# A change to a kernel

A Trainium2 kernel in Tile. Each change is traced through the code before it is run; then its result is given, and at the end why.

## The inputs

From the reference program:

~~~python
D_MODEL = 1024
BATCH = 1
SEQ = 512
DEPTH = 2
CHUNK = 64
Q_BLOCK = 128
MEM_LEN = 256
N_MIXERS = 2
ROPE_THETA = 500000.0
LN_EPS = 1e-5
DEEPNORM_ALPHA = (2.0 * DEPTH) ** 0.25
DEEPNORM_BETA = (8.0 * DEPTH) ** -0.25
DIFF_HEADS = 8
DIFF_HEAD_DIM = 64
DIFF_ROPE_DIM = DIFF_HEAD_DIM // 4
MLA_HEADS = 8
MLA_Q_RANK = 256
MLA_KV_RANK = 256
MLA_ROPE_DIM = 32
MLA_NOPE_DIM = 96
MLA_V_DIM = 128
IDX_HEADS = 16
IDX_DIM = 64
IDX_ROPE_DIM = IDX_DIM // 4
IDX_TOPK_MAX = 256
MEM_HEADS = 4
MEM_HEAD_DIM = D_MODEL // MEM_HEADS
N_GROUPS = 4
EXPERTS_PER_GROUP = 4
N_EXPERTS = N_GROUPS * EXPERTS_PER_GROUP
EXPERT_TOP_K = 2
EXPERT_FF = 512
N_DIFF_LAYERS = (DEPTH + 1) // 2
N_DSA_LAYERS = DEPTH // 2
kernel_name = "hybrid_diff_dsa_hmoe_deepnorm_encoder"
~~~

The reference program's inputs, by name, type and shape:

~~~text
x: float32 [1, 512, 1024]
mem: float32 [1, 256, 1024]
positions: int32 [1, 512]
a_w_in: float32 [1, 1024, 3072]
a_lambda: float32 [1, 4, 64]
a_subln_g: float32 [1, 128]
a_w_out: float32 [1, 1024, 1024]
b_w_in: float32 [1, 1024, 624]
b_q_norm_g: float32 [1, 256]
b_kv_norm_g: float32 [1, 256]
b_w_uq: float32 [1, 256, 1024]
b_w_qidx: float32 [1, 256, 1024]
b_w_uk: float32 [1, 8, 256, 96]
b_w_uv: float32 [1, 8, 256, 128]
b_w_out: float32 [1, 1024, 1024]
mem_w_kv: float32 [1024, 2048]
xa_w_q: float32 [2, 1024, 1024]
xa_w_out: float32 [2, 1024, 1024]
moe_w_group: float32 [2, 1024, 4]
moe_b_group: float32 [2, 4]
moe_w_expert: float32 [2, 1024, 16]
moe_b_expert: float32 [2, 16]
moe_w_gate: float32 [2, 16, 1024, 512]
moe_w_up: float32 [2, 16, 1024, 512]
moe_w_down: float32 [2, 16, 512, 1024]
ln_g: float32 [2, 3, 1024]
ln_b: float32 [2, 3, 1024]
~~~

## The kernel

This version passes the check below. Parts that the changes do not touch are left out, as marked.

~~~python
import math
import re
from contextlib import ExitStack
import numpy as np
import concourse.bass as bass
import concourse.tile as tile
from concourse import mybir
from concourse._compat import with_exitstack
from concourse.masks import make_identity
F32 = mybir.dt.float32
F32R = mybir.dt.float32r
F16 = mybir.dt.float16
BF16 = mybir.dt.bfloat16
I32 = mybir.dt.int32
AF = mybir.ActivationFunctionType
ALU = mybir.AluOpType
AX = mybir.AxisListType
ENG = mybir.EngineType
P = 128
D = 1024
S = 512
NT = S // P
MEM = 256
NE = 16
CHUNK = 64
EPS = 1e-5
ALPHA = (2.0 * 2) ** 0.25
NEG = -1.0e30
TOPK = 128
CAP = 128
NONE = 600
BIG = 4096.0
NX = 6
S0 = 2
DBL = (5, 11)
HP = 400
FILL = [["q2"], ["v1", "q3"], ["q4", "T"], ["v2", "q5"], ["m0", "q6"], ["v3", "q7"], ["m1", "m2"], ["m3"]]
NFIRST = 2
RING = 6
RAWS = 5
LNO = ("A0 A1 C0 A2 R01 H0 A3 T0 P0 R14 C1 H1 Wr T1 p0 P1 C2 F0 H2 T2 p1 P2 E0 C3 F1 H3 T3 p2 P3 Q0 E1 p3",
       "A0 A1 C0 A2 R02 C1 A3 H0 H1 C2 R24 C3 H2 H3")
DSA = ("F2 E2 q0 q1 F3 E3 q2 s0 s1 q3 s2 s3 u0 u1 u2 u3 "
       "k0 k1 k2 k3 k4 k5 k6 k7 v0 v1 v2 v3 x1 a0 x2 a1 x3 a2 a3")
SCT = 4
WB = 6
RB = 3
TWO_PI = 2.0 * math.pi
C1 = 6.28125
C2 = float(np.float32(np.round((TWO_PI - C1) * 2.0 ** 19) / 2.0 ** 19))
C3 = float(np.float32(TWO_PI - C1 - C2))
RMAGIC = 1.5 * 2.0 ** 23
PI_IN = 3.1415925
IF_ENG = [ENG.PE, ENG.DVE, ENG.Activation, ENG.Pool, ENG.SP]
@with_exitstack
def encoder(ctx: ExitStack, tc: tile.TileContext, I, out):
    nc = tc.nc
    const = ctx.enter_context(tc.tile_pool(name="const", bufs=1))
    sb = ctx.enter_context(tc.tile_pool(name="sb", bufs=2))
    ps = ctx.enter_context(tc.tile_pool(name="ps", bufs=2, space=bass.MemoryType.PSUM))
    dr = ctx.enter_context(tc.tile_pool(name="dr", bufs=1, space=bass.MemoryType.DRAM))
    def mm(name):
        return ps.tile([P, 512], F32, tag="mm", name=name, bufs=2)
    def tp(name):
        return ps.tile([P, 512], F32, tag="tp", name=name, bufs=2)
    def sc2(name):
        return ps.tile([P, 1024], F32, tag="sc", name=name, bufs=2)
    BUFS = dict(a=3, b=2, c=2, d=2, e=2, f=2, g=2)
    def t4(tag, name, shape=None, dtype=F32):
        return sb.tile(shape or [P, 1024], dtype, tag=tag, name=name, bufs=BUFS[tag])
    def t2(tag, name, shape=None, dtype=F32):
        return sb.tile(shape or [P, 512], dtype, tag=tag, name=name, bufs=BUFS[tag])
    def act8(name, shape, dtype=F32R):
        return sb.tile(shape, dtype, tag="act", name=name, bufs=8)
    def w8(name, shape, dtype=F32R):
        return sb.tile(shape, dtype, tag="W", name=name, bufs=WB)
    def r8(name, shape):
        return sb.tile(shape, F32, tag="R", name=name, bufs=RB)
    class Tall:
        def __init__(self, name, dtype=F32R):
            self.t = [act8(f"{name}{q}", [P, 4, S], dtype) for q in range(2)]
        def __call__(self, k, c=slice(0, S)):
            return self.t[k // 4][:, k % 4, c]
    def small(name, shape, dtype=F32, bufs=2):
        return sb.tile(shape, dtype, tag="_" + re.sub(r"\d+", "", name), name=name, bufs=bufs)
    ctx.enter_context(tc.manual_schedule(engines={ENG.SP, ENG.Pool}))
    ident = const.tile([P, P], F32, name="ident")
    make_identity(nc, ident)
    junk = const.tile([P, 1024], BF16, name="junk")
    iota = sb.tile([P, P], F32, tag="e", name="iotaw", bufs=BUFS["e"])
    nc.gpsimd.iota(iota, pattern=[[1, P]], base=0, channel_multiplier=0, allow_small_or_imprecise_dtypes=True)
    iota16 = const.tile([P, P], F16, name="iota16")
    nc.vector.tensor_copy(iota16, iota)
    pidx = const.tile([P, 1], F32, name="pidx")
    nc.gpsimd.iota(pidx, pattern=[[0, 1]], base=0, channel_multiplier=1, allow_small_or_imprecise_dtypes=True)
    tokm = const.tile([P, NT], F16, name="tokm")
    tokf = const.tile([P, NT], F32, name="tokf")
    for t in range(NT):
        nc.vector.tensor_scalar(tokf[:, t:t + 1], pidx, float(t * P - NONE), None, op0=ALU.add)
    nc.vector.tensor_copy(tokm, tokf)
    tokp = const.tile([P, NT, 3], F32, name="tokp")
    for t in range(NT):
        nc.vector.tensor_copy(tokp[:, t, 0:1], pidx)
        nc.vector.memset(tokp[:, t, 1:2], float(t * P - NONE))
        nc.vector.memset(tokp[:, t, 2:3], 0.0)
    tri = const.tile([P, P], BF16, name="tri")
    nc.vector.tensor_scalar(tri, iota, pidx, None, op0=ALU.is_gt)
    iota_w = iota
    iota = const.tile([P, NE], F32, name="iota")
    nc.vector.tensor_copy(iota, iota_w[:, 0:NE])
    ones_b = const.tile([P, P], BF16, name="ones_b")
    nc.vector.memset(ones_b, 1.0)
    emb = const.tile([64, P], F32R, name="emb")
    nc.vector.tensor_copy(emb[0:32, :], ident[0:32, :])
    nc.vector.tensor_copy(emb[32:64, 0:32], ident[32:64, 32:64])
    nc.vector.tensor_copy(emb[32:64, 32:], ident[32:64, 0:32].unsqueeze(1).to_broadcast([32, 3, 32]))
    posi = const.tile([P, NT], I32, name="posi")
    nc.gpsimd.dma_start(posi, I["positions"].rearrange("o (t p) -> p (o t)", p=P))
    CS = const.tile([P, NT, 32], F32, name="CS")
    SN = const.tile([P, NT, 32], F32, name="SN")
    CSD = const.tile([P, NT, 16], F32, name="CSD")
    SND = const.tile([P, NT, 16], F32, name="SND")
    def rope_tables():
        fr = const.tile([P, 16], F32, name="fr")
        freqs = (np.float64(500000.0) ** (-np.arange(16, dtype=np.float64) / 16.0)).astype(np.float32)
        for i in range(16):
            nc.gpsimd.memset(fr[:, i:i + 1], float(freqs[i]))
        posf = const.tile([P, NT], F32, name="posf")
        nc.vector.tensor_copy(posf, posi)
        ang = small("ang", [P, NT, 16], bufs=1)
        nc.vector.tensor_tensor(ang, posf.unsqueeze(2).to_broadcast([P, NT, 16]),
                                fr.unsqueeze(1).to_broadcast([P, NT, 16]), op=ALU.mult)
        kk = small("kk", [P, NT, 16], bufs=1)
        for m in (256.0, 1.0):
# ... lines 135 to 165 left out
    def wsplit(raw, hi, lo, scale=None, chunks=1):
        if scale is None:
            n = raw.shape[1] // chunks
            for c in (slice(j * n, j * n + n) for j in range(chunks)):
                nc.scalar.activation(hi[:, c], raw[:, c], AF.Copy)
                nc.vector.tensor_tensor(lo[:, c], raw[:, c], hi[:, c].bitcast(F32), op=ALU.subtract)
        elif not callable(scale):
            n = raw.shape[1] // 2
            for c in (slice(0, n), slice(n, 2 * n)):
                nc.scalar.activation(hi[:, c], raw[:, c], AF.Copy, scale=scale)
                nc.vector.scalar_tensor_tensor(lo[:, c], raw[:, c], scale, hi[:, c].bitcast(F32),
                                               op0=ALU.mult, op1=ALU.subtract)
        else:
            for k in range(raw.shape[1]):
                nc.scalar.activation(hi[:, k], raw[:, k], AF.Copy, scale=scale(k))
                nc.vector.scalar_tensor_tensor(lo[:, k], raw[:, k], scale(k), hi[:, k].bitcast(F32),
                                               op0=ALU.mult, op1=ALU.subtract)
        return hi, lo
    class Stream:
        def __init__(self):
            self.units, self.raw, self.n = [], {}, 0
        def add(self, name, src, shape=(P, 8, 256), scale=None, alloc=w8, depth=RB, raw=r8):
            loads = src if callable(src) else (lambda raw: [(raw, src)])
            self.units.append((name, loads, list(shape), scale, alloc, depth, raw))
        def ahead(self, depth, q=nc.sync):
            for m in range(self.n, min(self.n + depth, len(self.units))):
                if m not in self.raw:
                    nm, loads, shape, _, _, _, raw = self.units[m]
                    self.raw[m] = raw(f"{nm}r", shape)
                    for sl, src in loads(self.raw[m]):
                        q.dma_start(sl, src)
        def get(self, name, chunks=1):
            n = self.n
            nm, _, shape, scale, alloc, depth, _ = self.units[n]
            assert nm == name, (nm, name)
            self.ahead(1)
            W = wsplit(self.raw[n], alloc(name + "h", shape), alloc(name + "l", shape), scale, chunks)
            self.n += 1
            self.ahead(depth)
            return W
    U = Stream()
    def ts(t):
        return slice(t * P, (t + 1) * P)
    def mm3(o, terms, first=True, last=True):
        n = len(terms)
        for i, (lh, ll, rh, rl) in enumerate(terms):
            nc.tensor.matmul(o, lh, rh, start=first and i == 0, stop=False)
            nc.tensor.matmul(o, lh, rl, start=False, stop=False)
            nc.tensor.matmul(o, ll, rh, start=False, stop=last and i == n - 1)
    def split_evac(hi, lo, src):
        nc.scalar.activation(hi, src, AF.Copy)
        nc.vector.tensor_sub(lo, src, hi.bitcast(F32))
    def to_T(src, hT, t, name, halves=False):
# ... lines 219 to 223 left out
        for k in range(8):
            nc.tensor.transpose(pts[k // 4][:, ts(k % 4)], src[:, ts(k)], ident)
        c = slice(t * P, (t + 1) * P)
        for q in range(2):
            vq = pts[q].rearrange("p (k n) -> p k n", k=4)
            if len(hT) == 2:
                split_evac(hT[0].t[q][:, :, c], hT[1].t[q][:, :, c], vq)
            elif q == 0:
                nc.scalar.activation(hT[0].t[q][:, :, c], vq, AF.Copy)
            else:
                nc.vector.tensor_copy(hT[0].t[q][:, :, c], vq)
    def rope(dst, src, cs, sn, n, half, name):
        c = cs.unsqueeze(1).to_broadcast([P, n, 2 * half])
        t1 = small("rpa", [P, n, 2 * half], bufs=1)
        t2 = small("rpb", [P, n, 2 * half], bufs=1)
        nc.vector.tensor_tensor(t1, src, c, op=ALU.mult)
        nc.vector.tensor_tensor(t2[:, :, 0:half], src[:, :, half:],
                                sn[:, 0:half].unsqueeze(1).to_broadcast([P, n, half]), op=ALU.mult)
        nc.vector.tensor_tensor(t2[:, :, half:], src[:, :, 0:half],
                                sn[:, half:].unsqueeze(1).to_broadcast([P, n, half]), op=ALU.mult)
        nc.vector.tensor_tensor(dst, t1, t2, op=ALU.add)
    def load_gb(i, j, q=nc.gpsimd):
        g = t4("a", f"g{i}{j}")
        q.dma_start(g, I["ln_g"][i, j].partition_broadcast(P))
        b = t4("a", f"b{i}{j}")
        q.dma_start(b, I["ln_b"][i, j].partition_broadcast(P))
        return g, b
    def ln_stats(hx, sums, name, eps=EPS):
        nmu = small(name + "m", [P, 1])
        if len(sums) == 2:
            nc.vector.tensor_scalar(nmu, sums[0], sums[1], -1.0 / D, op0=ALU.add, op1=ALU.mult)
        else:
            nc.vector.tensor_scalar(nmu, sums[0], -1.0 / D, None, op0=ALU.mult)
        ss = small(name + "s", [P, 1])
        nc.scalar.activation(junk, hx, AF.Square, bias=nmu, accum_out=ss)
        return nmu, rsqrt(ss, 1, name, 1.0 / D, eps)
    def ln_scale(hx, nmu, gb):
        nc.vector.scalar_tensor_tensor(hx, hx, nmu, gb[0], op0=ALU.add, op1=ALU.mult)
    last_shift = [None]
    def ln_shift(hx, rstd, gb):
        last_shift[0] = nc.vector.scalar_tensor_tensor(hx, hx, rstd, gb[1], op0=ALU.mult, op1=ALU.add)
    def proj_part(o, oT, W, t, ks, last=False):
        mm3(o, [(oT[0](k, ts(t)), oT[1](k, ts(t)),
                 W[k // 4][0][:, k % 4, :], W[k // 4][1][:, k % 4, :]) for k in ks], ks[0] == 0, last)
    def out_proj(oT, src, ij, name, after, R=None, pre=None, begun=None):
# ... lines 269 to 271 left out
        for hf in range(2):
            early = begun if begun and hf == 0 else None
            W = early[0] if early else [U.get(f"{name}w{hf}{q}") for q in range(2)]
            for t in range(NT):
# ... lines 276 to 288 left out
                if hf == 1:
# ... lines 290 to 295 left out
                    if pre:
                        pre(t)
    def reload(src, name, tags="abcd", q=nc.gpsimd, t0=0):
        hx = []
        for t, tag in enumerate(tags, t0):
            x = t4(tag, f"{name}{t}")
            q.dma_start(x, src[ts(t), :])
            hx.append(x)
        return hx
    def diff_attention(x_ap):
# ... lines 306 to 323 left out
        nlam = const.tile([P, 1], F32, name="nlam")
# ... lines 325 to 330 left out
        QAB = [act8(f"qab{b}", [P, 4, S]) for b in range(2)]
        kS = {}
        vs = {}
        def qk_proj(h):
            W = U.get(f"wqk{h}") if h else W0
# ... lines 336 to 379 left out
        def v_proj(g):
            W = U.get(f"wv{g}")
            vs[g] = t4("b", f"V{g}", [P, NT, 256])
            for th in range(2):
                pv = mm(f"pv{g}{th}")
                for u in range(2):
                    c = ts(2 * th + u)
                    mm3(pv[:, u * 256:(u + 1) * 256],
                        [(hT[0](k, c), hT[1](k, c), W[0][:, k, :], W[1][:, k, :]) for k in range(8)])
                nc.any.tensor_copy(vs[g][:, 2 * th:2 * th + 2, :], pv.rearrange("p (u n) -> p u n", u=2))
        def finish(h):
            og, ssq = ogs.pop(h)
            rstd = rsqrt(ssq, NT, f"rms{h}", 1.0 / P, EPS)
            nc.vector.tensor_tensor(og, og, rstd.unsqueeze(2).to_broadcast([P, NT, P]), op=ALU.mult)
            pt = tp(f"oT{h}")
            for t in range(NT):
                nc.tensor.transpose(pt[:, ts(t)], og[:, t, :], ident)
            if h > 5:
                split_evac(oT[0](h), oT[1](h), pt)
            else:
                nc.any.tensor_copy(oF(h), pt)
        def attend(h):
            V = vs[h // 2][:, :, ts(h % 2)]
# ... lines 403 to 464 left out
    mk_d = dr.tile([4, P, 2, MEM], F32, name="mk_d")
    mv_d = dr.tile([4, P, 2, MEM], F32, name="mv_d")
    memT = []
    def mem_T():
        mh = w8("memTh", [P, 8, MEM])
        ml = w8("memTl", [P, 8, MEM])
        for u in range(2):
            mt = t4("d", f"mem{u}")
            nc.sync.dma_start(mt, I["mem"][0, u * P:(u + 1) * P, :])
            pt = sc2(f"mT{u}")
            for k in range(8):
                nc.tensor.transpose(pt[:, k * P:(k + 1) * P], mt[:, k * P:(k + 1) * P], ident)
            v = pt.rearrange("p (k n) -> p k n", k=8)
            split_evac(mh[:, :, ts(u)], ml[:, :, ts(u)], v)
        memT.extend([mh, ml])
    def mem_kv(h):
        mh, ml = memT
        W = U.get(f"mwk{h}")
# ... lines 483 to 490 left out
        W = U.get(f"mwv{h}")
# ... lines 492 to 499 left out
    def mem_attention(i, hT):
        oT = (Tall(f"xoTh{i}"), Tall(f"xoTl{i}"))
        Qs = {}
        def q_proj(h):
            nm = f"{i}{h}"
            W = U.get(f"xwq{nm}")
            Q = Qs[h] = t4("a", f"xQ{nm}", [P, 2, S])
# ... lines 507 to 518 left out
        KV, PR, PT = {}, {}, {}
        def scores(h):
            nm = f"{i}{h}"
            Q = Qs[h]
# ... lines 523 to 540 left out
        def turn(h):
            nm = f"{i}{h}"
            p_ = PR.pop(h)
            pt = sc2(f"xpT{nm}")
            for kt in range(2):
                for t in range(NT):
                    j = kt * NT + t
                    nc.tensor.transpose(pt[:, j * P:(j + 1) * P], p_[:, t, kt * P:(kt + 1) * P], ident)
            pT = PT[h] = t4("d", f"xpTs{nm}", [P, 2, S])
            pf = pT.rearrange("p a n -> p (a n)")
            nc.scalar.activation(pf[:, 0:512], pt[:, 0:512], AF.Copy)
            nc.vector.tensor_copy(pf[:, 512:1024], pt[:, 512:1024])
        def mix(h):
            nm = f"{i}{h}"
            kv, pT = KV.pop(h), PT.pop(h)
            for dt in range(2):
                o = tp(f"xo{nm}{dt}")
                for kt in range(2):
                    nc.tensor.matmul(o, kv[:, 1, kt, dt * P:(dt + 1) * P], pT[:, kt, :], start=kt == 0, stop=kt == 1)
                split_evac(oT[0](2 * h + dt), oT[1](2 * h + dt), o)
        with tc.manual_schedule(engines={ENG.PE}):
# ... lines 562 to 572 left out
            W = [U.get(f"xp{i}w0{kh}") for kh in range(2)]
# ... lines 574 to 585 left out
    h_d = dr.tile([S, D], F32, name="h_d")
    acc_d = dr.tile([S, D], F32, name="acc_d")
    def router_load(i):
        wr = t2("f", f"wr{i}", [P, 8, 20])
        nc.sync.dma_start(wr[:, :, 0:4], I["moe_w_group"][i].rearrange("(k p) n -> p k n", p=P))
        nc.sync.dma_start(wr[:, :, 4:20], I["moe_w_expert"][i].rearrange("(k p) n -> p k n", p=P))
        br = small(f"br{i}", [P, 20])
        nc.sync.dma_start(br[:, 0:4], I["moe_b_group"][i].partition_broadcast(P))
        nc.sync.dma_start(br[:, 4:20], I["moe_b_expert"][i].partition_broadcast(P))
        gc = small(f"gc{i}", [P, 2, 8])
        nc.sync.dma_start(gc[:, 0], I["ln_g"][i, 1].rearrange("(k p) -> p k", p=P))
        nc.sync.dma_start(gc[:, 1], I["ln_b"][i, 1].rearrange("(k p) -> p k", p=P))
        return wr, br, gc
# ... lines 599 to 625 left out
    def router_logits(R, t, stats):
        lg, rc = R["lg"][:, t, :], R["c"]
        nc.vector.scalar_tensor_tensor(lg, rc[:, 0:20], stats[0], lg, op0=ALU.mult, op1=ALU.add)
        nc.vector.tensor_tensor(lg, lg, R["lp"][:, 0:20], op=ALU.add)
        nc.vector.scalar_tensor_tensor(lg, lg, stats[1], rc[:, 20:40], op0=ALU.mult, op1=ALU.add)
    def router(i, R):
        lg = R["lg"]
        V = nc.vector
        n_ = [0]
        def T(shape, dtype=F32):
            n_[0] += 1
            if shape[1:] == [NT, NE] and dtype == F32:
                return sb.tile(shape, dtype, tag="rt", name=f"rt{i}_{n_[0]}", bufs=12)
            return sb.tile(shape, dtype, tag=f"rt{n_[0]}", name=f"rt{i}_{n_[0]}", bufs=1)
        def bc(x, n):
            return x.unsqueeze(2).to_broadcast([P, NT, n])
        def first(val, mx, n):
            m = T([P, NT, n])
            V.tensor_tensor(m, val, bc(mx, n), op=ALU.is_lt)
            V.scalar_tensor_tensor(m, m, 1000.0, iota[:, 0:n].unsqueeze(1).to_broadcast([P, NT, n]),
                                   op0=ALU.mult, op1=ALU.add)
            ix = T([P, NT])
            V.tensor_reduce(ix, m, axis=AX.X, op=ALU.min)
            oh = T([P, NT, n])
            V.tensor_tensor(oh, iota[:, 0:n].unsqueeze(1).to_broadcast([P, NT, n]), bc(ix, n), op=ALU.is_equal)
            return ix, oh
# ... lines 652 to 656 left out
        _, gsel = first(g, gm, 4)
# ... lines 658 to 662 left out
        m1 = T([P, NT])
        V.tensor_reduce(m1, ev, axis=AX.X, op=ALU.max)
        i1, oh1 = first(ev, m1, 16)
        e2 = T([P, NT, 16])
        V.scalar_tensor_tensor(e2, oh1, 3.0 * NEG, ev, op0=ALU.mult, op1=ALU.add)
        m2 = T([P, NT])
        V.tensor_reduce(m2, e2, axis=AX.X, op=ALU.max)
        i2, oh2 = first(e2, m2, 16)
        sel = T([P, NT, 16])
        V.tensor_tensor(sel, oh1, oh2, op=ALU.add)
# ... lines 673 to 718 left out
        d = T([P, NT])
        V.tensor_tensor(d, m2, m1, op=ALU.subtract)
        nc.scalar.activation(d, d, AF.Exp)
        cv = [T([P, NT, 8]), T([P, NT, 8])]
# ... lines 723 to 760 left out
        xm = t2("g", f"xm{i}", [P, NX, NE])
        V.tensor_tensor(xm, incl.unsqueeze(1).to_broadcast([P, NX, NE]),
                        iota[:, 0:NX].unsqueeze(2).to_broadcast([P, NX, NE]), op=ALU.is_le)
        V.tensor_reduce(xs, xm, axis=AX.X, op=ALU.add)
        V.tensor_scalar(xs, xs, float(NE - 1), None, op0=ALU.min)
        ex = T([P, NE])
        V.tensor_tensor(ex, exc, srv, op=ALU.subtract)
        V.tensor_tensor(xm, iota.unsqueeze(1).to_broadcast([P, NX, NE]),
                        xs.unsqueeze(2).to_broadcast([P, NX, NE]), op=ALU.is_equal)
        V.tensor_tensor(xm, xm, ex.unsqueeze(1).to_broadcast([P, NX, NE]), op=ALU.mult)
        V.tensor_reduce(xbl, xm, axis=AX.X, op=ALU.add)
        xsi = T([P, NX], I32)
# ... lines 773 to 776 left out
    def expert_units(i, e):
        def w(nm):
            a = I["moe_w_" + nm][i]
            return a[e] if isinstance(e, int) else a[bass.ds(e, 1)].rearrange("o a b -> (o a) b")
        us = []
        for nm in ("gate", "up"):
            for kh in range(2):
                us.append((w(nm).rearrange("(p k) f -> p k f", p=P)[:, 4 * kh:4 * kh + 4, :], [P, 4, 512]))
        for q in range(2):
            us.append((w("down").rearrange("(p k) f -> p k f", p=P)[:, 2 * q:2 * q + 2, :], [P, 2, 1024]))
        return us
    last_ix = [None]
    def slot_tokens(pos, nm):
        o = tp(f"pi{nm}")
        for t in range(NT):
            oh = sb.tile([P, P], F16, tag="ohf", name=f"oh{nm}{t}", bufs=8)
            nc.vector.tensor_scalar(oh, iota16, pos[:, t:t + 1], None, op0=ALU.is_equal)
            nc.tensor.matmul(o[:, 0:1], oh, tokm[:, t:t + 1], start=t == 0, stop=t == NT - 1)
        idx = small(f"ix{nm}", [P, 1], I32)
        last_ix[0] = nc.vector.tensor_scalar(idx, o[:, 0:1], float(NONE), None, op0=ALU.add)
        return idx
    def slot_rows(who, cv, e, base, nm):
        pw = small(f"pw{nm}", [P, NT, 8], bufs=2)
        pv = small(f"pv{nm}", [P, NT, 8], bufs=2)
        pb = small(f"pb{nm}", [P, NT, 6], BF16, bufs=3)
        for k, o in enumerate((pw, pv)):
            nc.vector.scalar_tensor_tensor(o, who[k].unsqueeze(2).to_broadcast([P, NT, 8]), e, cv[k],
                                           op0=ALU.is_equal, op1=ALU.mult)
        nc.vector.tensor_tensor(pw, pw, pv, op=ALU.add)
        nc.vector.tensor_copy(pb, pw[:, :, 2:8])
        oh = []
        for t in range(NT):
            oh.append(sb.tile([P, P], BF16, tag="ohf", name=f"oh{nm}{t}", bufs=8))
            nc.vector.tensor_scalar(oh[t], iota16, base, pw[:, t, 0:1], op0=ALU.add, op1=ALU.is_equal)
        return pw, pb, oh
    def slot_sums(rows, nm):
        o = tp(f"pi{nm}")
        for t in range(NT):
            nc.tensor.matmul(o[:, 0:6], rows[2][t], rows[1][:, t, :], start=t == 0, stop=t == NT - 1)
        return o
    def slot_out(rows, o, nm):
        sw = small(f"sw{nm}", [P, 2], bufs=8)
        nc.vector.tensor_reduce(sw, o[:, 0:6].rearrange("p (a b) -> p a b", a=2), axis=AX.X, op=ALU.add)
        idx = small(f"sx{nm}", [P, 1], I32, bufs=8)
        nc.vector.tensor_scalar(idx, sw[:, 1:2], float(NONE), None, op0=ALU.add)
        return idx, sw[:, 0:1], rows[0]
    def slots(who, cv, e, base, nm):
        rows = slot_rows(who, cv, e, base, nm)
        return slot_out(rows, slot_sums(rows, nm), nm)
    def gather_begin(nm):
        x = t4("a", f"xg{nm}")
        nc.gpsimd.memset(x, 0.0)
        return x
    def gather(idx, x):
        nc.gpsimd.indirect_dma_start(out=x, out_offset=None, in_=h_d[:, :],
                                     in_offset=bass.IndirectOffsetOnAxis(ap=idx[:, 0:1], axis=0),
                                     bounds_check=S - 1, oob_is_err=False)
    def turn_mm(x, nm):
        pt = sc2(f"xgT{nm}")
        for k in range(8):
            nc.tensor.transpose(pt[:, ts(k)], x.rearrange("n (p k) -> n k p", k=8)[:, k, :], ident)
        return pt.rearrange("p (k n) -> p k n", k=8)
    def turn_out(pt, nm, both=None):
        if both is None:
            both = (t4("b", f"xh{nm}", [P, 8, P], F32R), t4("c", f"xl{nm}", [P, 8, P], F32R))
        split_evac(both[0], both[1], pt)
        return both
    def ff_in(o, kh, xT, W):
        for l in range(2):
            for k in range(4):
                a = 4 * kh + k
                for r in range(2 - l):
                    nc.tensor.matmul(o, xT[l][:, a, :], W[r][:, k, :], start=a == l == r == 0,
                                     stop=a == 7 and l == 1)
    def hid_T(hid, nm):
        pt = tp(f"hT{nm}")
        for f in range(4):
            nc.tensor.transpose(pt[:, ts(f)], hid.rearrange("n (p k) -> n k p", k=4)[:, f, :], ident)
        return pt
    def hid_split(pt, nm, tag="e"):
        hs = [t2(tag, f"hs{v}{nm}", [P, 512], F32R) for v in "hl"]
        split_evac(hs[0], hs[1], pt)
        return hs
    def put_back(py, ix, sw, nm):
        y = t4("d", f"y{nm}")
        for n, o in enumerate(py) if isinstance(py, list) else [(slice(None), py)]:
            nc.scalar.activation(y if n == slice(None) else y[:, n * 512:(n + 1) * 512], o, AF.Copy, scale=sw)
        nc.gpsimd.indirect_dma_start(out=acc_d[:, :], out_offset=bass.IndirectOffsetOnAxis(ap=ix[:, 0:1], axis=0),
                                     in_=y, in_offset=None, bounds_check=S - 1, oob_is_err=False,
                                     compute_op=ALU.add)
    def down_part(q, py, hs, Dq, halves=(0, 1)):
        for f in range(2):
            for n in halves:
                c = slice(n * 512, (n + 1) * 512)
                o = py[n] if isinstance(py, list) else py[:, c]
                for k, (a, b) in enumerate(((0, 0), (0, 1), (1, 0))):
                    nc.tensor.matmul(o, hs[a][:, ts(2 * q + f)], Dq[b][:, f, c], start=q == f == k == 0,
                                     stop=q == f == 1 and k == 2)
    def moe_order():
        order = []
        for p in range(NE):
            down = [(p - 1, 4), (p - 1, 5)] if p else []
            into = [(p, j) for j in range(4)]
            order += into + down if p + 1 < NE else into[:2] + down + into[2:] + [(p, 4), (p, 5)]
        return order
    ORDER = moe_order()
    class Cells:
        def __init__(self, i):
            self.i, self.t = i, {}
        def tile(self, key, alloc, dtype):
            if key not in self.t:
                self.t[key] = alloc(f"cell{self.i}_{'_'.join(map(str, key))}", [P, 2048], dtype)
            return self.t[key]
        def view(self, t, shape):
            return t.rearrange("p (a b) -> p a b", a=shape[1])
        def raw(self, n):
            def get(name, shape):
                q = n % RAWS
                if q < RB:
                    t = self.tile(("r", q), lambda nm, sh, dt: r8(nm, sh), F32)
                else:
                    t = self.tile(("r", q), act8, F32)
                return self.view(t, shape)
            return get
        def part(self, n):
            k = iter("hl")
            def get(name, shape):
                q = n % RING
                return self.view(self.tile((next(k), q), w8 if 1 <= q <= 3 else act8, F32R), shape)
            return get
    CELLS = {i: Cells(i) for i in range(2)}
    PERM, XU = {}, {}
    def moe(i, R, early, before, store, after, order, first):
        rt = router(i, R)
        xg, xT = {}, {}
        blocks = {p: ([p, NE + DBL.index(p)] if p in DBL else [p]) for p in range(NE)}
        for v in range(2):
            xg[v] = gather_begin(f"{i}_{v}")
        posm = next(rt)
        SX = {}
        def rows(v):
            p = v if v < NE else DBL[v - NE]
            return slot_rows(who, cv, prm[:, p:p + 1], BIG if v < NE else BIG + CAP, f"{i}_{v}")
        def block(j):
            nm = f"{i}_x{j}"
            ix, sw, _ = slots(who, cv, xtra["e"][:, j:j + 1], xtra["b"][:, j:j + 1], nm)
            nc.gpsimd.memset(XG, 0.0)
            gather(ix, XG)
            for q in range(2):
                o = tp(f"xgT{nm}{q}").rearrange("p (k n) -> p k n", k=4)
                for k in range(4):
                    nc.tensor.transpose(o[:, k, :], XG.rearrange("n (p k) -> n k p", k=8)[:, 4 * q + k, :], ident)
                split_evac(XT[0][:, 4 * q:4 * q + 4, :], XT[1][:, 4 * q:4 * q + 4, :], o)
            ev = nc.values_load(xtra["ei"][0:1, j:j + 1], engines=[ENG.SP], min_val=0, max_val=NE - 1)
            us = expert_units(i, ev)
            def W(q):
                src, shape = us[q]
                hi, lo, raw = [t.rearrange("p (a b) -> p a b", a=shape[1]) for t in X]
                nc.sync.dma_start(raw, src)
                nc.scalar.activation(hi, raw, AF.Copy)
                nc.vector.tensor_tensor(lo, raw, hi.bitcast(F32), op=ALU.subtract)
                return hi, lo
# ... lines 939 to 946 left out
            hs = hid_split(hid_T(hid, nm), nm)
            py = [mm(f"py{nm}{n}") for n in range(2)]
            for q in range(2):
                down_part(q, py, hs, W(4 + q))
            put_back(py, ix, sw, nm)
        def extra(j):
            with tc.If(nx > j):
                block(j)
                if j + 1 < NX:
                    extra(j + 1)
        def last_select():
            sel = t2("g", f"bsel{i}", [P, S], F32R)
            ix = small(f"lx{i}", [P, 1])
            nc.vector.tensor_copy(ix, SX[NE - 1][0])
            for t in range(NT):
                nc.vector.tensor_scalar(sel[:, ts(t)], iota16, float(t * P), ix, op0=ALU.add, op1=ALU.is_equal)
            return sel, SX[NE - 1][2]
# ... lines 964 to 966 left out
        def refill(n):
            while made[0] < min(len(ORDER), n + RING + 1):
                p, j = ORDER[made[0]]
                unit[made[0]] = U.get(f"mw{i}_{p}_{j}")
                made[0] += 1
        def take(p, j):
            n = used[0]
            assert ORDER[n] == (p, j), (ORDER[n], p, j)
            used[0] += 1
            return unit.pop(n), n
        pg, pu, hid, pt, hs, py, R_ = {}, {}, {}, {}, {}, {}, {}
        def name(v):
            return f"{i}_{v}"
        def way_in(o, cur, p, j):
            W, n = take(p, j)
            for v in cur:
                if j % 2 == 0:
                    o[v] = mm(f"p{'gu'[j // 2]}{name(v)}")
                ff_in(o[v], j % 2, xT[v], W)
            return n
        def way_down(p):
            for q in range(2):
                W, n = take(p, 4 + q)
                for v in blocks[p]:
                    if q == 0:
                        py[v] = sc2(f"py{name(v)}")
                    down_part(q, py[v], hs[v], W)
                if q:
                    for v in blocks[p]:
                        put_back(py.pop(v), *SX[v][:2], name(v))
                yield n
        def turn(v):
            pt = turn_mm(xg.pop(v), name(v))
            return lambda: xT.__setitem__(v, turn_out(pt, name(v)))
        with tc.manual_schedule(engines={ENG.PE, ENG.Activation, ENG.DVE}):
            for v in range(S0):
                gather(slot_tokens(posm[:, :, v], name(v)), xg[v])
            prm, PERM[i] = next(rt)
            turn(0)()
# ... lines 1006 to 1008 left out
            for p in range(NE):
                cur, nxt = blocks[p], blocks.get(p + 1, [])
                new = blocks.get(p + 2, [])
                for v in new:
                    xg[v] = gather_begin(name(v))
                if p < S0:
                    new = new + [p]
                for v in new:
                    R_[v] = rows(v)
                if late is not None:
                    refill(late)
                    late = None
# ... lines 1021 to 1042 left out
                for v in new:
                    SX[v] = slot_out(R_[v], pts.pop(v), name(v))
                    if v != p:
                        gather(SX[v][0], xg[v])
                for v in nxt[:1]:
                    turn(v)()
# ... lines 1049 to 1051 left out
                    refill(next(down))
                    late = next(down)
                for v in nxt[1:]:
                    turn(v)()
                pts = [hid_T(hid[v], name(v)) for v in cur]
                for k, v in enumerate(cur):
                    hs[v] = hid_split(pts[k], name(v), "eg"[k])
                if p + 3 == NE:
                    sel, wsel = last_select()
                if p == 12:
                    nx = nc.values_load(xtra["n"][0:1, 0:1], engines=IF_ENG, min_val=0, max_val=NX)
            W = [take(NE - 1, 4 + q)[0] for q in range(2)]
            hT = hs[NE - 1]
            py = sc2(f"py{i}_{NE - 1}")
            down_part(0, py, hT, W[0])
            for n in range(2):
                down_part(1, py, hT, W[1], (n,))
            gb = (t4("c", f"mg{i}"), t4("b", f"mb{i}"))
            nc.sync.dma_start(gb[0], I["ln_g"][i, 2].partition_broadcast(P))
            nc.sync.dma_start(gb[1], I["ln_b"][i, 2].partition_broadcast(P))
            early()
            X = [CELLS[i].t[key] for key in (("h", 0), ("l", 0), ("r", RB))]
            XG = CELLS[i].t["r", RB + 1][:, 0:D]
            XT = [CELLS[i].t[v, 4][:, 0:D].rearrange("p (k n) -> p k n", k=8) for v in "hl"]
            extra(0)
        nm = name(NE - 1)
        hx = reload(acc_d, f"mhx{i}", "aaab")
        yh, yl = (t4("d", f"by{v}{i}", [P, D], F32R) for v in "hl")
        def begin():
            for n in range(2):
                c = slice(n * 512, (n + 1) * 512)
                split_evac(yh[:, c], yl[:, c], py[:, c])
        sums, nmu, ss = (small(f"m{v}{i}", [P, NT]) for v in "snq")
        def add(t):
            pc = sc2(f"pc{nm}{t}")
            for n in range(2):
                c = slice(n * 512, (n + 1) * 512)
                nc.tensor.matmul(pc[:, c], sel[:, ts(t)], yh[:, c], start=True, stop=False)
                nc.tensor.matmul(pc[:, c], sel[:, ts(t)], yl[:, c], start=False, stop=True)
            nc.vector.scalar_tensor_tensor(hx[t], pc, wsel[:, t, 1:2], hx[t], op0=ALU.mult, op1=ALU.add,
                                           accum_out=sums[:, t:t + 1])
            nc.vector.tensor_scalar(nmu[:, t:t + 1], sums[:, t:t + 1], -1.0 / D, None, op0=ALU.mult)
            nc.scalar.activation(junk, hx[t], AF.Square, bias=nmu[:, t:t + 1], accum_out=ss[:, t:t + 1])
        rstd = {}
        def root(r):
            y = rsqrt(ss[:, r], r.stop - r.start, f"mln{i}{r.start}", 1.0 / D, EPS / ALPHA ** 2, NT)
            for t in range(r.start, r.stop):
                rstd[t] = y[:, t - r.start:t - r.start + 1]
        steps = dict(A=add, C=lambda t: ln_scale(hx[t], nmu[:, t:t + 1], gb),
                     H=lambda t: (ln_shift(hx[t], rstd[t], gb), store(t, hx[t])))
        before()
        with tc.manual_schedule(engines={ENG.DVE}):
            begin()
            for st in order.split():
                if st[0] == "R":
                    root(slice(int(st[1]), int(st[2])))
                elif st[0] in steps:
                    steps[st[0]](int(st[1:]))
                else:
                    after(st, hx)
    def dsa(hT, W3):
        cT = [act8(f"cT{x}", [P, 4, S]) for x in "hl"]
        krT = t2("f", "krT", [64, S], F32R)
        kiT = [t2("g", "kiTa", [P, S]), t2("f", "kiTb", [P, S])]
        cns, kks = {}, {}
        for u in range(2):
            nc.gpsimd.memset(kiT[u][64 * (1 - u):64 * (1 - u) + 64, :], 0.0)
        widx = const.tile([P, NT, 16], F32, name="widx")
        pbs = {}
        def compress_mm(t):
            c = ts(t)
            pb = pbs[t] = sc2(f"bp{t}")
            p1 = pb[:, 0:512]
            for j, W in enumerate(W3[0:2]):
                mm3(p1[:, j * 256:(j + 1) * 256],
                    [(hT[0](k, c), hT[1](k, c), W[0][:, k, :], W[1][:, k, :]) for k in range(8)])
        def compress_r(t):
            c = ts(t)
            mm3(pbs[t][:, 512:624], [(hT[0](k, c), hT[1](k, c), W3[2][0][:, k, :], W3[2][1][:, k, :]) for k in range(8)])
        def compress(t):
# ... lines 1132 to 1139 left out
            for j in range(2):
                nc.scalar.activation(cn[:, j * 256:(j + 1) * 256], p1[:, j * 256:(j + 1) * 256], AF.Copy,
                                     scale=rstd[:, j:j + 1])
            nc.scalar.activation(widx[:, t, :], p2[:, 96:112], AF.Copy, scale=1.0 / 32)
            kk = kks[t] = small(f"bkk{t}", [P, 192], bufs=1)
            rope(kk[:, 0:32].unsqueeze(1), p2[:, 0:32].unsqueeze(1), CS[:, t], SN[:, t], 1, 16, f"brk{t}")
            nc.scalar.activation(kk[:, 80:128], p2[:, 48:96], AF.Copy)
            rope(kk[:, 64:80].unsqueeze(1), p2[:, 32:48].unsqueeze(1), CSD[:, t], SND[:, t], 1, 8, f"bri{t}")
            nc.vector.tensor_copy(kk[:, 32:64], kk[:, 0:32])
            nc.vector.tensor_copy(kk[:, 128:192], kk[:, 64:128])
        def compress_T(t):
# ... lines 1151 to 1154 left out
            nc.tensor.transpose(pk[:, P:2 * P], kk[:, 64:192], ident)
            nc.scalar.activation(krT[:, c], pk[0:64, 0:P], AF.Copy)
            nc.vector.tensor_sub(krT[32:64, c], pk[32:64, 0:P], krT[32:64, c].bitcast(F32))
            nc.scalar.activation(kiT[0][0:64, c], pk[0:64, P:2 * P], AF.Copy)
            nc.scalar.activation(kiT[1][64:128, c], pk[64:128, P:2 * P], AF.Copy)
            pt = tp(f"bcT{t}")
            for j in range(4):
                nc.tensor.transpose(pt[:, ts(j)], cn[:, ts(j)], ident)
            split_evac(cT[0][:, :, c], cT[1][:, :, c], pt.rearrange("p (j n) -> p j n", j=4))
        def qproj(W, t, n, half, cs, sn, dst, name):
            c = ts(t)
            pq = sc2(f"{name}p{t}")
            for hf in range(2):
                hs = slice(hf * 512, hf * 512 + 512)
                mm3(pq[:, hs], [(cT[0][:, k, c], cT[1][:, k, c], W[0][:, k, hs], W[1][:, k, hs])
                                for k in range(2)])
            d = D // n
            q = t4("a", f"{name}q{t}", [P, n, d])
            pv = pq.rearrange("p (n d) -> p n d", n=n)
            nc.scalar.activation(q[:, :, 2 * half:], pv[:, :, 2 * half:], AF.Copy)
            rope(q[:, :, 0:2 * half], pv[:, :, 0:2 * half], cs[:, t], sn[:, t], n, half, f"{name}r{t}")
            qf = q.rearrange("p n d -> p (n d)")
            for u in range(2):
# ... lines 1178 to 1183 left out
                else:
                    nc.scalar.activation(dst.t[u][:, :, c], v, AF.Copy)
        qiT = Tall("qiT", F32)
        qT = Tall("bqT", F32)
        W2 = {}
        def qi(t):
            if "qi" not in W2:
                W2["qi"] = U.get("bwqi")
            qproj(W2["qi"], t, 16, 8, CSD, SND, qiT, "qi")
        def uq(t):
            if "uq" not in W2:
                W2["uq"] = U.get("bwuq")
            qproj(W2["uq"], t, 8, 16, CS, SN, qT, "uq")
        mk3 = t2("g", "mask3", [P, 4 * P])
        mk = t4("d", "mask", [P, 6 * P])
        masks = {}
        def scores(t):
# ... lines 1201 to 1203 left out
            if t == 0:
                nc.gpsimd.memset(m, 0.0)
                nc.gpsimd.memset(m[0:CHUNK, CHUNK:P], NEG)
                return
            for pr in range(8):
                pl = sc2(f"il{t}{pr}").rearrange("p (c n) -> p c n", c=2)
                r_ = t4("a", f"ir{t}{pr}", [P, 2, 512])
                for u in range(2):
                    nc.tensor.matmul(pl[:, u, 0:n], qiT(pr, ts(t)), kiT[u][:, 0:n])
# ... lines 1213 to 1221 left out
        def uk(h):
            if "uk" not in W2:
                W2["uk"] = U.get("bwuk")
            Wuk = W2["uk"]
            o = mm(f"bk{h}")
            nc.tensor.matmul(o, emb, krT, start=True, stop=False)
            for k in range(2):
                for a, b in ((0, 0), (0, 1), (1, 0)):
                    nc.tensor.matmul(o, Wuk[a][:, k, h, :], cT[b][:, 2 + k, :], start=False,
                                     stop=k == 1 and a == 1)
            nc.scalar.activation(kT(h), o, AF.Copy)
        V = []
        def uv(t):
# ... lines 1235 to 1240 left out
            for hf in range(2):
                hs = slice(hf * 512, hf * 512 + 512)
                mm3(pv[:, hs], [(cT[0][:, 2 + k, c], cT[1][:, 2 + k, c],
                                 Wuv[0][:, k, 4 * hf:4 * hf + 4, :], Wuv[1][:, k, 4 * hf:4 * hf + 4, :])
                                for k in range(2)])
            vt = V[t // 2][:, t % 2, :]
            nc.scalar.activation(vt[:, 0:512], pv[:, 0:512], AF.Copy)
            nc.any.tensor_copy(vt[:, 512:1024], pv[:, 512:1024])
        def topk(t):
            m = masks[t]
            for r in range(TOPK // 8):
                m8 = small(f"m8{t}{r}", [P, 8], bufs=4)
                nc.vector.max(m8, m)
                nc.vector.match_replace(out=m, in_to_replace=m8, in_values=m, imm_value=3.0e8 * NEG)
            nc.vector.tensor_scalar(m, m, 3.0e8 * NEG, NEG, op0=ALU.not_equal, op1=ALU.mult)
        oT = []
        sc_ = float((32 + 96) ** -0.5)
        def attend(t):
            n = (t + 1) * P
            c = ts(t)
            ot = t4("c", f"bo{t}")
            for g in range(2):
                po = mm(f"bpo{t}{g}")
# ... lines 1264 to 1298 left out
        def begin_qi(t):
            W2["qi"] = U.get("bwqi")
        steps = dict(P=compress_mm, p=compress_r, F=compress, E=compress_T, Q=begin_qi, q=qi, u=uq, s=scores, k=uk, v=uv, x=topk, a=attend)
        def run(order):
            for st in order.split():
                steps[st[0]](int(st[1:]))
        return run, oT
    gsub = const.tile([P, 1], F32, name="gsub")
    gq = const.tile([P, 2], F32, name="gq")
    gkv = const.tile([P, 2], F32, name="gkv")
    def plan():
        def k256(ap, c):
            return ap[:, c:c + 256].rearrange("(k p) n -> p k n", p=P)
        def k2(ap):
            return ap.rearrange("(k p) n -> p k n", p=P)
        w_in = I["a_w_in"][0]
        def qk(h):
            def loads(raw):
                return [(raw[:, :, ts(j)],
                         w_in[:, j * D + h * P:j * D + (h + 1) * P].rearrange("(k p) n -> p k n", p=P))
                        for j in range(2)]
            U.add(f"wqk{h}", loads)
        def v(g):
            U.add(f"wv{g}", k256(w_in, 2 * D + g * 256))
        def m(h):
            U.add(f"mwk{h}", k256(I["mem_w_kv"], h * 256))
            U.add(f"mwv{h}", k256(I["mem_w_kv"], D + h * 256))
# ... lines 1326 to 1328 left out
        def proj(name, ap, scale=None):
            for hf in range(2):
                for q in range(2):
                    U.add(f"{name}w{hf}{q}", k256(ap, hf * 512 + q * 256), scale=scale)
        def bq(k):
            return gq[:, k:k + 1]
        def bkv(k):
            return gkv[:, k:k + 1]
        def heads(ap, w):
            def loads(raw):
                if w < P:
                    nc.gpsimd.memset(raw[:, :, :, 0:P - w], 0.0)
                return [(raw[:, k, :, P - w:], ap[:, ts(k), :].rearrange("h p n -> p h n")) for k in range(2)]
            return loads
# ... lines 1343 to 1363 left out
                def loads(raw, i=i, p=p, j=j):
                    if (i, p) not in XU:
                        e = p
                        if p >= S0:
                            e = nc.values_load(PERM[i][0:1, p:p + 1], engines=[ENG.SP], min_val=0, max_val=NE - 1)
                        XU[i, p] = expert_units(i, e)
                    return [(raw, XU[i, p][j][0])]
# ... lines 1371 to 1378 left out
    h2_d = dr.tile([S, D], F32, name="h2_d")
    oT = diff_attention(x_ap)
    nl = 2
    for i in range(nl):
        hT = (Tall(f"hTh{i}"), Tall(f"hTl{i}"))
        def after0(t, h):
            nc.gpsimd.dma_start(h_d[ts(t), :], h)
            to_T(h, hT, t, f"hT{i}{t}")
# ... lines 1387 to 1389 left out
        R = router_begin(i, *wr)
        def after1(t, h):
            nc.gpsimd.dma_start(h_d[ts(t), :], h)
            nc.sync.dma_start(acc_d[ts(t), :], h)
        first = []
        def pre(t):
            if t < NFIRST:
                first.append(U.get(f"mw{i}_{ORDER[t][0]}_{ORDER[t][1]}"))
        out_proj(oT, h_d, (i, 1), f"xp{i}", after1, R, pre, begun)
        gT, W3, D3 = [], [], []
        def early():
            if i + 1 < nl:
                U.ahead(RB)
                W3.extend(U.get(n, SCT) for n in ("bwq", "bwkv"))
        def before():
            if i + 1 < nl:
                gT.extend([Tall("gTh"), Tall("gTl")])
                D3.extend(dsa(gT, W3))
        def store(t, h):
            if i + 1 == nl:
                nc.sync.dma_start(out[0, ts(t), :], h)
            else:
                nc.sync.dma_start(h2_d[ts(t), :], h)
        def after2(st, hx):
            if st == "Wr":
                W3.append(U.get("bwr", SCT))
            elif st[0] == "T":
                to_T(hx[int(st[1])], gT, int(st[1]), f"gT{i}{st[1]}", True)
            else:
                D3[0](st)
# ... lines 1420 to 1423 left out
_INS = ["x", "mem", "positions", "a_w_in", "a_lambda", "a_subln_g", "a_w_out",
# ... lines 1425 to 1428 left out
_OUTS = [((1, 512, 1024), "float32")]
def kernel(**inputs):
# ... lines 1431 to 1434 left out
    for name in _INS:
        a = np.ascontiguousarray(inputs[name])
        arrays[f"in_{name}_dram"] = a
        aps[name] = nc.dram_tensor(f"in_{name}_dram", a.shape, mybir.dt.from_np(a.dtype), kind="ExternalInput").ap()
    outs = [nc.dram_tensor(f"out_{i}_dram", shape, mybir.dt.from_np(np.dtype(d)), kind="ExternalOutput").ap()
# ... lines 1440 to 1445 left out
~~~

## The check

Each version is built for the chip and then run in the instruction-level simulator with its race detector on. The run must end, and the outputs must be finite and agree with the reference within bounds. A version can fail by a data race, a semaphore race, a deadlock, NaN or inf, wrong values, a read of memory that it has not written, or a refusal by the build. The simulator fills memory that was never written with NaN and refuses most reads of bytes that still belong to an earlier tile. Tile gives a tile its slot at its first write; tiles of one tag take their slots in the order in which the code first writes them, while other ready work may be reordered; a deadlock over slots is found when the kernel is built.

## Change 1, to the kernel above

~~~diff
--- before.py
+++ after.py
@@ -1070,17 +1070,16 @@
             nc.sync.dma_start(gb[0], I["ln_g"][i, 2].partition_broadcast(P))
             nc.sync.dma_start(gb[1], I["ln_b"][i, 2].partition_broadcast(P))
             early()
+            yh, yl = (t4("d", f"by{v}{i}", [P, D], F32R) for v in "hl")
+            for n in range(2):
+                c = slice(n * 512, (n + 1) * 512)
+                split_evac(yh[:, c], yl[:, c], py[:, c])
             X = [CELLS[i].t[key] for key in (("h", 0), ("l", 0), ("r", RB))]
             XG = CELLS[i].t["r", RB + 1][:, 0:D]
             XT = [CELLS[i].t[v, 4][:, 0:D].rearrange("p (k n) -> p k n", k=8) for v in "hl"]
             extra(0)
         nm = name(NE - 1)
         hx = reload(acc_d, f"mhx{i}", "aaab")
-        yh, yl = (t4("d", f"by{v}{i}", [P, D], F32R) for v in "hl")
-        def begin():
-            for n in range(2):
-                c = slice(n * 512, (n + 1) * 512)
-                split_evac(yh[:, c], yl[:, c], py[:, c])
         sums, nmu, ss = (small(f"m{v}{i}", [P, NT]) for v in "snq")
         def add(t):
             pc = sc2(f"pc{nm}{t}")
@@ -1101,7 +1100,6 @@
                      H=lambda t: (ln_shift(hx[t], rstd[t], gb), store(t, hx[t])))
         before()
         with tc.manual_schedule(engines={ENG.DVE}):
-            begin()
             for st in order.split():
                 if st[0] == "R":
                     root(slice(int(st[1]), int(st[2])))
~~~

### Trace

1. The diff by hunk.
 - Hunk 1: inside the `with tc.manual_schedule(engines={ENG.PE, ENG.Activation, ENG.DVE})` block, after `early()` and before `X = ...` and `extra(0)`, it creates `yh, yl` (tag `d`, [P, 1024] F32R). It fills them with two `split_evac` calls from `py`, a two-bank tile of tag `sc`.
 - Same hunk, lower: the old `yh, yl` creation and the `begin` function leave the code after `hx = reload(...)`.
 - Hunk 2: the call `begin()` leaves the DVE-ordered block after `before()`.

2. Names and values. `add(t)` reads `yh[:, c]` and `yl[:, c]`; both names are bound earlier in the same function, so the closure finds them. `py` is `sc2(f"py{i}_{NE - 1}")`, written by `down_part(0, py, hT, W[0])` and by `down_part(1, py, hT, W[1], (n,))` for n = 0 and 1. At n = 0 the columns are 0:512, at n = 1 they are 512:1024. The last matmul of each half has `q == f == 1 and k == 2`, so both halves are complete before the moved reads. Each half of `yh` and `yl` is written once before any read.

3. Legality. `split_evac` is an ACT copy from PSUM into SBUF, then a DVE subtract with `py` in PSUM and `hi.bitcast(F32)` in SBUF. That is one PSUM tensor input, within the VectorE rule for PSUM, and the instructions are the same as before. ACT and DVE both read a `py` bank, but the DVE subtract needs the ACT output, so these two reads of one half are ordered. Between halves, ACT reads bank 1 while DVE reads bank 0. No same-bank access is left unordered here.

4. PSUM slots. Is `py` held any longer? Its last reader used to follow `extra(0)` and now precedes it, so tag `sc` is freed earlier. The printed lines of `block` take `tp` and `mm` tiles, not `sc`. No pressure is added there.

5. SBUF slots of tag `d`. `BUFS = dict(a=3, b=2, c=2, d=2, ...)` gives two slots. Before the new writes, the last `d` tiles are the `y` tiles of `put_back` for the blocks through p = 14; each is released when its scatter to `acc_d` ends. Nothing after the change holds those back, so `yh` takes one slot and `yl` the other. Both `d` slots are then full.

6. When are those two released? A release depends on all accessors of the tile. The last readers are the matmuls in `add(t)`: `sel[:, ts(t)], yh[:, c]` and `sel[:, ts(t)], yl[:, c]`, for t = 0 to 3. Both order strings hold A0, A1, A2 and A3, so the last reads come at A3. All of them lie after `extra(0)`, after the reload of `acc_d` and after `before()`.

7. Does anything between step 5 and step 6 need tag `d`? `extra(0)` opens `with tc.If(nx > j)` and calls `block(0)`. That block ends with `put_back(py, ix, sw, nm)`, whose first line is `y = t4("d", f"y{nm}")`, followed by an ACT write for n = 0. This is the third live tile in a tag of two slots. The code recurses up to j = 5, so six such tiles are traced. The runtime value of `nx` does not matter: the branch body is built and scheduled whatever it holds.

8. Could the scheduler reorder its way out? The first write of `y{i}_x0` needs the slot of `yh`, which needs the `add` matmuls. Those are PE instructions. PE is in manual order around the block, and the instructions of an If are one unit that cannot interleave with those outside it. Further, `add(0)` accumulates into `hx[0]`, which `reload(acc_d, ...)` fills, and `acc_d` is the target of the block's scatter-add, so the reload must follow the If. Tag order also puts `yh`, `yl` first and `y` third. The cycle is: `y` waits for the release of `yh`, that waits for `add`, and `add` waits for the end of the If that contains `y`.

9. Was the same cycle present before? There, `yh` and `yl` were first written by `begin()`, after the six `y` tiles, so those tiles cycled through two slots and drained into DMAs before `yh` needed one. The move creates the cycle.

10. Remaining places. `before()` creates the `d` tile `mask` for layer 0, formerly and now first written at a score step after the adds; it adds no earlier demand. Part of `block` is left out, but its printed final `put_back` suffices.

11. Weighing. Arithmetic and operands hold up. The slot cycle on tag `d` occurs on every schedule, already in layer 0, and is met while the kernel is built. The forecast is a deadlock over slots.

Verdict before the run: it deadlocks (chance of passing: 3 in 100).

### Result

The version deadlocked.

~~~text
DeadlockException: Deadlock detected!
Tile y0_x0_8294 (needed by I-8135, BassTileConditionalBlock from kernel.py::953) is waiting for a slot of tag 'd' of pool 'sb' (bufs=2); all of that tag's slots are held by byh0_8129, byl0_8130.
Tile pc0_152_9176 (needed by I-9177, InstMatmult from kernel.py::1088) is waiting for a slot of tag 'sc' of pool 'ps' (bufs=2); all of that tag's slots are held by pc0_150_9159, pc0_151_9167.
If the tiles on a line above must be live at the same time, raise bufs= for their tag or give some of them another tag.
  line 1439, in kernel: with tile.TileContext(nc, schedule_with_timeline_sim=True) as tc:
~~~

## Trying a fix

Steps 7 and 8 found it: `y0_x0` inside the If at line 953 needs tag `d`, while `byh0` and `byl0` hold both slots. The second line, `pc0_152` behind `pc0_150` and `pc0_151`, follows, because their adds await the reload behind that If.

~~~diff
--- before.py
+++ after.py
@@ -1071,5 +1071,5 @@
             nc.sync.dma_start(gb[1], I["ln_b"][i, 2].partition_broadcast(P))
             early()
-            yh, yl = (t4("d", f"by{v}{i}", [P, D], F32R) for v in "hl")
+            yh, yl = (CELLS[i].t[v, 4][:, D:2 * D] for v in "hl")
             for n in range(2):
                 c = slice(n * 512, (n + 1) * 512)
~~~

Tag `d` is left to the `y` tiles, with no new space. Unit 94 fills cell 4 and its last reader is `down_part(0, ...)`; `XT` takes only columns 0:1024 and `X` other cells. Cell 4 now keeps two of eight `act` slots until A3, but T0, the first step writing `gT`, follows A3. The early `py` evacuation stays. The main risk is a left-out line that needs those slots sooner. Chance of passing: 88 in 100.

The patched version passed the check.

The run confirms that no slot cycle is left; it was not a run on a chip. The patch cures the fault and keeps the early evacuation of `py`. What it gives up is the earlier release of cell 4, whose two `act` tiles now stay held until the last `add` matmuls. No printed line needs them sooner; for left-out lines the passing build speaks.

## Why change 1 failed

The rule is that a tile first written before an If, and released only by work that depends on the If, must leave the block the slots that it takes. The code gives both halves: `BUFS` gives tag `d` two slots, and `put_back` needs one, while `hx[t]` is reloaded from the `acc_d` that the block updates. Before the change, `begin()` came after `extra(0)`, so no `y` tile depended on `yh` or `yl`.

On a chip. The build stops while the instructions are being ordered, so no program exists and nothing reaches a chip.

The trace in hindsight. The forecast was right, and steps 5 to 7 decided it, with the dependence through `hx[0]` and `acc_d` in step 8.

One link in step 8 does not hold: "PE is in manual order around the block" is true of `extra(0)` itself, but the step uses it to hold the `add` matmuls behind the If, and for them it is false. That `with` ends after `extra(0)`, and `add` runs in a block that puts only DVE in manual order, beside SP and Pool, which are so for the whole kernel. The message has `pc0_150` and `pc0_151` already holding slots, so tiles of two adds were placed while the If still waited. The third stopped on tag `sc`, a link the trace did not name.

The result settles that the failure comes in layer 0, as step 11 said.

To carry over. When the first write of a tile moves ahead of a conditional block, compare the slots of its tag that stay free with those that the block needs, and follow the moved tile's last reader through its own tags, here `sc`, to see whether it needs the block to finish.
